# Transformer layer with differential and stick-breaking attention and squared-ReLU MLP

A Trainium2 kernel in Tile, and a series of changes to it. Each change is traced through the code, then its result is given.

The kernel streams every weight matrix in chunks through `wpool`. `issue_conv` splits each half chunk into a float32r high part on ScalarE and a remainder on VectorE, and `products_acc` or `products_T` runs three products per block into PSUM accumulators. `run_jobs` walks the job list in order, calls the hooks that prepare the transposed activations and the norm factors, and advances the generators in `side`, which do rotary embedding, both kinds of attention and the head norms between projection jobs. The factors of the first norm, the head norms and the final norm come from `Ln` and `Exp` on ScalarE followed by one Newton step on VectorE; the MLP norm enters squared and needs only `nc.vector.reciprocal`. The factors of the first norm and of the MLP norm are applied after the projections. Tile derives all semaphores from the order in which the code writes and reads each tile. The last output group of the MLP is finished one token tile at a time by `finish_tokens`, which also stores the result.

## The inputs

The reference program's inputs, by name, type and shape:

~~~text
x: float32 [1, 256, 2048]
ln1: float32 [1, 2048]
w_in: float32 [1, 2048, 6144]
lambda_q1: float32 [1, 64]
lambda_k1: float32 [1, 64]
lambda_q2: float32 [1, 64]
lambda_k2: float32 [1, 64]
diff_head_norm: float32 [1, 128]
sb_head_norm: float32 [1, 128]
w_out: float32 [1, 2048, 2048]
ln2: float32 [1, 2048]
w_mlp_in: float32 [1, 2048, 8192]
w_mlp_out: float32 [1, 8192, 2048]
ln_f: float32 [2048]
~~~

## The kernel

This version passes the check below.

~~~python
import math
from collections import deque
from contextlib import ExitStack
import concourse.bass as bass
import concourse.tile as tile
from concourse import mybir
from concourse.masks import make_identity
from concourse._compat import with_exitstack
F32 = mybir.dt.float32
F32R = mybir.dt.float32r
BF16 = mybir.dt.bfloat16
AF = mybir.ActivationFunctionType
ALU = mybir.AluOpType
AX = mybir.AxisListType
PSUM = bass.MemoryType.PSUM
P = 128
S = 256
D = 2048
DFF = 4 * D
NT = S // P
KT = D // P
NB = 512
CK = 4
HK = 2
HG = 4
EPS = 1e-6
NEG = -1e30
BIG = 3.0e38
LAM_INIT = 0.8 - 0.6 * math.exp(-0.3 * 0)
W_BUFS = 3
S_BUFS = 4
AHEAD = 3
@with_exitstack
def tile_hybrid_layer(
    ctx: ExitStack,
    tc: tile.TileContext,
    x: bass.AP,
    ln1: bass.AP,
    w_in: bass.AP,
    lambda_q1: bass.AP,
    lambda_k1: bass.AP,
    lambda_q2: bass.AP,
    lambda_k2: bass.AP,
    diff_head_norm: bass.AP,
    sb_head_norm: bass.AP,
    w_out: bass.AP,
    ln2: bass.AP,
    w_mlp_in: bass.AP,
    w_mlp_out: bass.AP,
    ln_f: bass.AP,
    rope: bass.AP,
    out: bass.AP,
):
    nc = tc.nc
    nc.scalar.preload_act_table_set("natural_log_exp_and_others")
    cpool = ctx.enter_context(tc.tile_pool(name="cpool", bufs=1))
    wpool = ctx.enter_context(tc.tile_pool(name="wpool", bufs=W_BUFS))
    spool = ctx.enter_context(tc.tile_pool(name="spool", bufs=S_BUFS))
    apool = ctx.enter_context(tc.tile_pool(name="apool", bufs=16))
    tiny = ctx.enter_context(tc.tile_pool(name="tiny", bufs=4))
    x_v = x[0].rearrange("(t p) c -> p t c", p=P)
    xt = [cpool.tile([P, NT, NB], F32, tag=f"x{nb}", name=f"x{nb}") for nb in range(4)]
    rows1 = cpool.tile([KT, P], F32, name="rows1")
    rows2 = cpool.tile([KT + 2, P], F32, name="rows2")
    lamv = cpool.tile([P, 4, 64], F32, name="lamv")
    rope_t = cpool.tile([P, NT, 2, 16], F32, name="rope_t")
    def small_loads():
        nc.sync.dma_start(rows2[0:KT, :], ln2[0].rearrange("(k p) -> k p", p=P))
        nc.sync.dma_start(rows2[KT:KT + 1, :], diff_head_norm)
        nc.sync.dma_start(rows2[KT + 1:KT + 2, :], sb_head_norm)
        nc.sync.dma_start(rope_t, rope)
        for i, l in enumerate((lambda_q1, lambda_k1, lambda_q2, lambda_k2)):
            nc.sync.dma_start(lamv[:, i, :], l[0].partition_broadcast(P))
    ident = cpool.tile([P, P], F32, name="ident")
    make_identity(nc, ident)
    one_c = cpool.tile([P, 1], F32, name="one_c")
    nc.vector.memset(one_c, 1.0)
    eps_c = cpool.tile([P, 1], F32, name="eps_c")
    nc.vector.memset(eps_c, EPS)
    three_c = cpool.tile([P, 1], F32, name="three_c")
    nc.vector.memset(three_c, 3.0)
    identb = cpool.tile([P, P], BF16, name="identb")
    nc.gpsimd.tensor_copy(identb, ident)
    negtri = cpool.tile([P, P], F32, name="negtri")
    nc.gpsimd.memset(negtri, -1.0)
    nc.gpsimd.affine_select(out=negtri, in_=negtri, compare_op=ALU.is_ge, fill=0.0,
                            base=0, pattern=[[-1, P]], channel_multiplier=1)
    negone = cpool.tile([P, P], F32, name="negone")
    nc.gpsimd.memset(negone, -1.0)
    dmask = cpool.tile([P, 2 * P], BF16, name="dmask")
    smask = cpool.tile([P, 2 * P], BF16, name="smask")
    nc.gpsimd.memset(dmask, 0.0)
    nc.gpsimd.memset(smask, 0.0)
    for seg in (0, 1):
        sl = dmask[:, seg * P:(seg + 1) * P]
        nc.gpsimd.affine_select(out=sl, in_=sl, compare_op=ALU.is_ge, fill=NEG,
                                base=0, pattern=[[-1, P]], channel_multiplier=1)
        sl = smask[:, seg * P:(seg + 1) * P]
        nc.gpsimd.affine_select(out=sl, in_=sl, compare_op=ALU.is_ge, fill=NEG,
                                base=-1, pattern=[[1, P]], channel_multiplier=-1)
    negtri_r = cpool.tile([P, P], F32R, name="negtri_r")
    nc.vector.tensor_copy(negtri_r, negtri)
    def rsqrt_mean(ss, n, width, name, r):
        v = tiny.tile([P, n], F32, tag=f"v{n}", name=f"v_{name}")
        nc.vector.tensor_scalar(v, ss, 1.0 / width, EPS, op0=ALU.mult, op1=ALU.add)
        vc = tiny.tile([P, n], F32, tag=f"vc{n}", name=f"vc_{name}")
        nc.vector.tensor_scalar_min(vc, v, BIG)
        lv = tiny.tile([P, n], F32, tag=f"lv{n}", name=f"lv_{name}")
        nc.scalar.activation(lv, vc, AF.Ln)
        r0 = tiny.tile([P, n], F32, tag=f"r0{n}", name=f"r0_{name}")
        nc.scalar.activation(r0, lv, AF.Exp, scale=-0.5)
        a = tiny.tile([P, n], F32, tag=f"a{n}", name=f"a_{name}")
        nc.vector.scalar_tensor_tensor(a, vc, -0.5, r0, op0=ALU.mult, op1=ALU.mult)
        nc.vector.tensor_tensor(a, a, r0, op=ALU.mult)
        nc.vector.scalar_tensor_tensor(a, a, 1.5, r0, op0=ALU.add, op1=ALU.mult)
        nc.vector.scalar_tensor_tensor(r, v, BIG, a, op0=ALU.is_le, op1=ALU.mult)
    def split_pair(dst, ps, g, per_kt):
        if per_kt:
            for j in range(HK):
                pj = ps[:, j * S:(j + 1) * S]
                nc.scalar.activation(dst[:, j, 0, :], pj, AF.Copy, scale=g[:, j:j + 1])
                nc.vector.scalar_tensor_tensor(dst[:, j, 1, :], pj, g[:, j:j + 1],
                                               dst[:, j, 0, :].bitcast(F32),
                                               op0=ALU.mult, op1=ALU.subtract)
        else:
            pv = ps.rearrange("p (k s) -> p k s", k=HK)
            nc.scalar.activation(dst[:, :, 0, :], pv, AF.Copy, scale=g)
            nc.vector.scalar_tensor_tensor(dst[:, :, 1, :], pv, g,
                                           dst[:, :, 0, :].bitcast(F32),
                                           op0=ALU.mult, op1=ALU.subtract)
    jobs = []
    chunks = []
    def add_chunk(view, products, after=None, pools=None):
        c = len(chunks)
        chunks.append(view)
        nh = CK // HK
        for h in range(nh):
            jobs.append((c, h, products, after if h == nh - 1 else None, pools))
    wt = {}
    sp = {}
    state = {"dma": 0, "conv": 0, "job": 0}
    def issue_dma():
        c = state["dma"]
        if c < len(chunks):
            t = wpool.tile([P, CK, NB], F32, tag="w", name=f"w{c}")
            if c == 0:
                for h in range(2):
                    cs = slice(h * S, (h + 1) * S)
                    nc.sync.dma_start(xt[0][:, :, cs], x_v[:, :, cs])
                    if h == 0:
                        nc.sync.dma_start(rows1, ln1[0].rearrange("(k p) -> k p", p=P))
                    nc.sync.dma_start(t[:, h * HK:(h + 1) * HK, :], chunks[0][:, h * HK:(h + 1) * HK, :])
            else:
                if c < len(xt):
                    nc.sync.dma_start(xt[c], x_v[:, :, c * NB:(c + 1) * NB])
                nc.sync.dma_start(t, chunks[c])
            if c == 1:
                small_loads()
            wt[c] = t
            state["dma"] += 1
    def issue_conv():
        i = state["conv"]
        if i >= len(jobs):
            return
        c, h, _, _, pools = jobs[i]
        state["conv"] += 1
        if c is None:
            return
        w = wt[c][:, h * HK:(h + 1) * HK, :]
        ph, pl = pools or ((spool, "wh"), (spool, "wl"))
        wh = ph[0].tile([P, HK, NB], F32R, tag=ph[1], name=f"wh{i}")
        for j in (range(HK) if i == 0 else (slice(0, HK),)):
            state["wh"] = nc.scalar.copy(wh[:, j], w[:, j])
        wl = pl[0].tile([P, HK, NB], F32R, tag=pl[1], name=f"wl{i}")
        for j in (range(HK) if i == 0 else (slice(0, HK),)):
            state["wl"] = nc.vector.tensor_tensor(wl[:, j], w[:, j], wh[:, j].bitcast(F32), op=ALU.subtract)
        sp[i] = (wh, wl)
        if h == CK // HK - 1:
            del wt[c]
            issue_dma()
    side = deque()
    hooks = {}
    def tick(n=2):
        for task in list(side)[:n]:
            try:
                next(task)
            except StopIteration:
                side.remove(task)
    def run_jobs(upto, nside=2):
        while state["job"] < upto:
            i = state["job"]
            if i in hooks:
                hooks[i]()
            while state["conv"] < min(i + 1 + (AHEAD if i >= 6 else 1), len(jobs)):
                issue_conv()
            c, h, products, after, _ = jobs[i]
            products(h, *sp.pop(i, (None, None)))
            if after is not None:
                after()
            tick(nside)
            state["job"] += 1
    def products_acc(get_acc, act, k0, first, last):
        def f(h, wh, wl):
            acc = get_acc()
            for j in range(HK):
                kt = k0 + h * HK + j
                a = act(kt)
                for t in range(NT):
                    st = slice(t * P, (t + 1) * P)
                    s0 = first and h == 0 and j == 0
                    s1 = last and h == CK // HK - 1 and j == HK - 1
                    nc.tensor.matmul(acc[t], a[:, 0, st], wh[:, j, :], start=s0, stop=False)
                    nc.tensor.matmul(acc[t], a[:, 0, st], wl[:, j, :], start=False, stop=False)
                    state["mm"] = nc.tensor.matmul(acc[t], a[:, 1, st], wh[:, j, :], start=False, stop=s1)
        return f
    def products_T(get_acc, act, k0, done):
        def f(h, wh, wl):
            acc = get_acc()
            for i in range(NB // P):
                fs = slice(i * P, (i + 1) * P)
                for j in range(HK):
                    kt = k0 + h * HK + j
                    a = act(kt)
                    nc.tensor.matmul(acc[i], wh[:, j, fs], a.rearrange("p a s -> p (a s)"),
                                     start=kt == 0, stop=False, skip_group_check=True)
                    state["mm"] = nc.tensor.matmul(acc[i][:, S:2 * S], wl[:, j, fs], a[:, 0, :],
                                                   start=False, stop=kt == KT - 1, skip_group_check=True)
                if kt == KT - 1:
                    done(i)
        return f
    xs = [None] * (KT // HK)
    mixT = [None] * (KT // HK)
    def act_xs(kt):
        return xs[kt // HK][:, kt % HK]
    def act_mix(kt):
        return mixT[kt // HK][:, kt % HK]
    ps_acc = ctx.enter_context(tc.tile_pool(name="ps_acc", bufs=4, space=PSUM))
    ps_tp = ctx.enter_context(tc.tile_pool(name="ps_tp", bufs=1, space=PSUM))
    attn = ExitStack()
    ap_ = attn.enter_context(tc.tile_pool(name="attn", bufs=2))
    ps_sc = attn.enter_context(tc.tile_pool(name="ps_sc", bufs=1, space=PSUM))
    ps_o = attn.enter_context(tc.tile_pool(name="ps_o", bufs=1, space=PSUM))
    def norm_columns(rows, n, name):
        gps = ps_sc.tile([P, n], F32, tag="sc", name=f"ps_{name}")
        nc.tensor.transpose(gps, rows, ident[:n, :n])
        g = cpool.tile([P, n], F32, name=name)
        nc.vector.tensor_copy(g, gps)
        return g
    gT = {}
    ghd = cpool.tile([P, 1], F32, name="ghd")
    neglam = cpool.tile([P, 1], F32, name="neglam")
    ss1 = cpool.tile([P, NT, 4], F32, name="ss1")
    rstd1 = cpool.tile([P, NT], F32, name="rstd1")
    rstd_dq = cpool.tile([P, NT], F32, name="rstd_dq")
    rstd_row = {k: cpool.tile([P, S], F32, name=f"rstd_row_{k}") for k in ("sq", "sk")}
    def sumsq(dst, src, name):
        junk = cpool.tile([P, NB], F32, tag="junk", name=f"junk_{name}")
        nc.scalar.activation(junk, src, AF.Square, accum_out=dst)
    def x_columns(nb):
        def f():
            if nb == 0:
                gT[1] = norm_columns(rows1, KT, "g1T")
            for p2 in (2 * nb, 2 * nb + 1):
                pool, tag = ((ps_tp, "tp"), (ps_o, "o"))[p2 % 2]
                tp = pool.tile([P, HK * S], F32, tag=tag, name=f"xtp{p2}")
                for j in range(HK):
                    kt = p2 * HK + j
                    for t in range(NT):
                        nc.tensor.transpose(tp[:, j * S + t * P:j * S + (t + 1) * P],
                                            xt[nb][:, t, (kt % 4) * P:(kt % 4 + 1) * P], ident)
                xs[p2] = apool.tile([P, HK, 2, S], F32R, tag="act", name=f"xs{p2}")
                split_pair(xs[p2], tp, gT[1][:, p2 * HK:(p2 + 1) * HK], True)
        return f
    for nb in range(4):
        hooks[max(0, 2 * nb - 1)] = x_columns(nb)
    def x_norm():
        for nb in range(4):
            for t in range(NT):
                sumsq(ss1[:, t, nb:nb + 1], xt[nb][:, t, :], f"x{nb}{t}")
        ss1t = tiny.tile([P, NT], F32, tag="sst", name="ss1t")
        nc.vector.tensor_reduce(ss1t, ss1, axis=AX.X, op=ALU.add)
        rsqrt_mean(ss1t, NT, D, "rstd1", rstd1)
        nc.vector.tensor_scalar_mul(rstd_dq, rstd1, 64.0 ** -0.5)
        dg = ap_.tile([P, NT, P], F32, tag="on", name="rstd_diag", bufs=1)
        for t in range(NT):
            nc.vector.tensor_scalar_mul(dg[:, t, :], ident, rstd1[:, t:t + 1])
        rp = ps_sc.tile([P, S], F32, tag="sc", name="rstd_row_ps")
        nc.tensor.matmul(rp, negone, dg.rearrange("p t s -> p (t s)"), start=True, stop=True)
        nc.vector.tensor_scalar_mul(rstd_row["sk"], rp, -1.0)
        nc.vector.tensor_scalar_mul(rstd_row["sq"], rp, -(128.0 ** -0.5))
    def parameters():
        g = norm_columns(rows2, KT + 2, "g2T")
        gT[2] = g
        nc.vector.tensor_scalar_mul(ghd, g[:, KT:KT + 1], 1.0 - LAM_INIT)
        lamp = cpool.tile([P, 2, 64], F32, name="lamp")
        nc.vector.tensor_tensor(lamp, lamv[:, 0::2, :], lamv[:, 1::2, :], op=ALU.mult)
        lams = cpool.tile([P, 2], F32, name="lams")
        nc.vector.tensor_reduce(lams, lamp, axis=AX.X, op=ALU.add)
        lame = cpool.tile([P, 2], F32, name="lame")
        nc.scalar.activation(lame, lams, AF.Exp)
        nc.vector.scalar_tensor_tensor(neglam, lame[:, 1:2], -LAM_INIT, lame[:, 0:1],
                                       op0=ALU.add, op1=ALU.subtract)
    def x_norm_parameters():
        with ExitStack() as st:
            st.enter_context(tc.issue_after(state["wh"].ins))
            st.enter_context(tc.issue_after(state["wl"].ins))
            st.enter_context(tc.issue_after(state["mm"].ins))
            x_norm()
            parameters()
    hooks[6] = x_norm_parameters
    grp = {}
    def prep_task(kind):
        src = grp[kind, "src"]
        v = src.rearrange("p t (g c) -> p t g c", c=64)
        cs = rope_t[:, :, 0:1, :]
        sn = rope_t[:, :, 1:2, :]
        ro = ap_.tile([P, NT, 8, 16], F32, tag="ro", name=f"ro_{kind}", bufs=1)
        rs = ap_.tile([P, NT, 8, 16], F32, tag="rs", name=f"rs_{kind}", bufs=1)
        for t in range(NT):
            nc.vector.tensor_tensor(ro[:, t, :, 0:8], v[:, t, :, 8:16],
                                    sn[:, t, :, 0:8].broadcast_to([P, 8, 8]), op=ALU.mult)
            nc.vector.tensor_tensor(ro[:, t, :, 8:16], v[:, t, :, 0:8],
                                    sn[:, t, :, 8:16].broadcast_to([P, 8, 8]), op=ALU.mult)
            nc.vector.tensor_tensor(rs[:, t], v[:, t, :, 0:16],
                                    cs[:, t].broadcast_to([P, 8, 16]), op=ALU.mult)
            nc.vector.tensor_tensor(v[:, t, :, 0:16], ro[:, t], rs[:, t], op=ALU.add)
        yield
        dst = ap_.tile([P, HG, S], F32, tag="qkT", name=f"T_{kind}", bufs=4)
        for hp in range(HG // 2):
            tp = ps_tp.tile([P, 2 * S], F32, tag="tp", name=f"tp_{kind}_{hp}")
            for hh in range(2):
                h = hp * 2 + hh
                for t in range(NT):
                    nc.tensor.transpose(tp[:, hh * S + t * P:hh * S + (t + 1) * P],
                                        src[:, t, h * P:(h + 1) * P], ident)
            yield
            nc.vector.tensor_copy(dst[:, hp * 2:hp * 2 + 2, :],
                                  tp.rearrange("p (h s) -> p h s", h=2))
        grp[kind] = dst
    def finish_pair(o, g, kt2, name):
        ov = o.rearrange("p (g c) -> p g c", c=P)
        sq = ap_.tile([P, 4, P], F32, tag="sq", name=f"sq_{name}", bufs=1)
        nc.scalar.activation(sq, ov, AF.Square)
        ss = tiny.tile([P, 4], F32, tag="hss", name=f"hss_{name}")
        nc.vector.tensor_reduce(ss, sq, axis=AX.X, op=ALU.add)
        r = tiny.tile([P, 4], F32, tag="hr", name=f"hr_{name}")
        rsqrt_mean(ss, 4, P, name, r)
        on = ap_.tile([P, 4, P], F32, tag="on", name=f"on_{name}", bufs=1)
        nc.vector.tensor_tensor(on, ov, r.unsqueeze(2).broadcast_to([P, 4, P]), op=ALU.mult)
        yield
        tp = ps_tp.tile([P, 2 * S], F32, tag="tp", name=f"mtp_{name}")
        for i in range(4):
            nc.tensor.transpose(tp[:, i * P:(i + 1) * P], on[:, i, :], ident)
        yield
        mixT[kt2] = apool.tile([P, HK, 2, S], F32R, tag="act", name=f"mixT{kt2}")
        split_pair(mixT[kt2], tp, g, False)
    def diff_task(gi):
        while f"dk{gi}" not in grp:
            yield
        qT, kT, v = grp[f"dq{gi}"], grp[f"dk{gi}"], grp[f"dv{gi}", "src"]
        for h in range(HG):
            nm = f"d{gi}{h}"
            sc = ps_sc.tile([P, 2, 512], F32, tag="sc", name=f"sc_{nm}")
            for m in range(2):
                dm = slice(m * 64, (m + 1) * 64)
                nc.tensor.matmul(sc[:, m, P:3 * P], identb, dmask, start=True, stop=False,
                                 skip_group_check=True)
                nc.tensor.matmul(sc[:, m, 0:S], qT[dm, h, P:S], kT[dm, h, 0:S],
                                 start=False, stop=False, skip_group_check=True)
                nc.tensor.matmul(sc[:, m, S:S + P], qT[dm, h, 0:P], kT[dm, h, 0:P],
                                 start=False, stop=True, skip_group_check=True)
            yield
            nm4 = tiny.tile([P, 2, 2], F32, tag="nmax", name=f"nmax_{nm}")
            nc.vector.tensor_reduce(nm4[:, 1, :], sc[:, :, 0:S], axis=AX.X, op=ALU.max, negate=True)
            nc.vector.tensor_reduce(nm4[:, 0, :], sc[:, :, S:S + P], axis=AX.X, op=ALU.max, negate=True)
            e = ap_.tile([P, 2, 3 * P], F32, tag="e", name=f"e_{nm}", bufs=3)
            es = tiny.tile([P, 2, 2], F32, tag="es", name=f"es_{nm}")
            segs = {1: slice(0, S), 0: slice(S, S + P)}
            for qt in (1, 0):
                for m in range(2):
                    nc.scalar.activation(e[:, m, segs[qt]], sc[:, m, segs[qt]], AF.Exp,
                                         bias=nm4[:, qt, m:m + 1],
                                         accum_out=es[:, qt, m:m + 1])
            er = tiny.tile([P, 2, 2], F32, tag="er", name=f"er_{nm}")
            nc.vector.reciprocal(er, es)
            nc.vector.tensor_scalar_mul(er[:, :, 1], er[:, :, 1], neglam)
            w = e[:, 0, :]
            for qt in (1, 0):
                s = segs[qt]
                nc.vector.tensor_scalar_mul(e[:, 1, s], e[:, 1, s], er[:, qt, 1:2])
                nc.vector.scalar_tensor_tensor(w[:, s], w[:, s], er[:, qt, 0:1], e[:, 1, s],
                                               op0=ALU.mult, op1=ALU.add)
            yield
            tp = ps_tp.tile([P, 2 * S], F32, tag="tp", name=f"wtp_{nm}")
            for i in range(3):
                nc.tensor.transpose(tp[:, i * P:(i + 1) * P], w[:, i * P:(i + 1) * P], ident)
            wT = ap_.tile([P, 3 * P], F32, tag="wT", name=f"wT_{nm}")
            nc.scalar.copy(wT, tp[:, :3 * P])
            yield
            if h % 2 == 0:
                o = ps_o.tile([P, 512], F32, tag="o", name=f"o_{nm}")
            pv_products(o, h, [wT[:, S:S + P]], [wT[:, 0:P], wT[:, P:S]], v)
            if h % 2 == 1:
                yield
                yield from finish_pair(o, ghd, (gi * HG + h) // 2, nm)
    def pv_products(o, h, lhs0, lhs1, v):
        for qt, lhs in ((0, lhs0), (1, lhs1)):
            c0 = ((h % 2) * 2 + qt) * P
            for kb, l in enumerate(lhs):
                nc.tensor.matmul(o[:, c0:c0 + P], l, v[:, kb, h * P:(h + 1) * P],
                                 start=kb == 0, stop=kb == len(lhs) - 1)
    def sb_task(gi):
        while f"sk{gi}" not in grp:
            yield
        qT, kT = grp[f"sq{gi}"], grp[f"sk{gi}"]
        for hp in range(HG // 2):
            nm = f"s{gi}{hp}"
            sc = ps_sc.tile([P, 2, 512], F32, tag="sc", name=f"sc_{nm}")
            for hh in range(2):
                h = hp * 2 + hh
                nc.tensor.matmul(sc[:, hh, P:3 * P], identb, smask, start=True, stop=False,
                                 skip_group_check=True)
                for i, (kb, qt) in enumerate(((0, 1), (0, 0), (1, 1))):
                    nc.tensor.matmul(sc[:, hh, i * P:(i + 1) * P], kT[:, h, kb * P:(kb + 1) * P],
                                     qT[:, h, qt * P:(qt + 1) * P],
                                     start=False, stop=False, skip_group_check=True)
            yield
            z = sc[:, :, :3 * P]
            t = ap_.tile([P, 2, 3 * P], F32, tag="e", name=f"t_{nm}", bufs=3)
            nc.scalar.activation(t, z, AF.Abs)
            nc.scalar.activation(t, t, AF.Exp, scale=-1.0)
            nc.scalar.activation(t, t, AF.Ln, bias=one_c)
            nc.vector.scalar_tensor_tensor(t, z, 0.0, t, op0=ALU.max, op1=ALU.add)
            th = ap_.tile([P, 2, 3 * P], F32R, tag="th", name=f"th_{nm}", bufs=1)
            tl = ap_.tile([P, 2, 3 * P], F32R, tag="tl", name=f"tl_{nm}", bufs=1)
            nc.scalar.copy(th, t)
            nc.vector.tensor_tensor(tl, t, th.bitcast(F32), op=ALU.subtract)
            yield
            yield
            for hh in range(2):
                nc.tensor.matmul(sc[:, hh, 0:P], negone, t[:, hh, 2 * P:3 * P],
                                 start=False, stop=False, skip_group_check=True)
                nc.tensor.matmul(sc[:, hh, 0:3 * P], negtri_r, th[:, hh, :],
                                 start=False, stop=False, skip_group_check=True)
                nc.tensor.matmul(sc[:, hh, 0:3 * P], negtri_r, tl[:, hh, :],
                                 start=False, stop=True, skip_group_check=True)
            yield
            a = ap_.tile([P, 2, 3 * P], F32, tag="e", name=f"a_{nm}", bufs=3)
            nc.scalar.activation(a, z, AF.Exp)
            while (f"sv{gi}", "src") not in grp:
                yield
            yield
            v = grp[f"sv{gi}", "src"]
            o = ps_o.tile([P, 512], F32, tag="o", name=f"o_{nm}")
            for hh in range(2):
                pv_products(o, hp * 2 + hh, [a[:, hh, P:2 * P]], [a[:, hh, 0:P], a[:, hh, 2 * P:3 * P]], v)
            yield
            yield from finish_pair(o, gT[2][:, KT + 1:KT + 2], KT // HK // 2 + (gi * HG + hp * 2) // 2, nm)
    cols = {"dq": 0, "dk": 1024, "dv": 2048, "sq": 3072, "sk": 4096, "sv": 5120}
    order = [f"{k}{g}" for g2 in ("d", "s") for g in range(2) for k in (g2 + "q", g2 + "k", g2 + "v")]
    def proj_T_block(kind):
        c0 = cols[kind[:2]] + int(kind[2]) * NB
        acc = {}
        dst = {}
        def get_acc():
            if not acc:
                for i in range(HG):
                    acc[i] = ps_acc.tile([P, NB], F32, tag="acc", name=f"acc_{kind}{i}")
                dst[0] = ap_.tile([P, HG, S], F32, tag="qkT", name=f"T_{kind}", bufs=4)
            return acc
        def done(i):
            t1 = ap_.tile([P, S], F32, tag="t1", name=f"t1_{kind}{i}", bufs=1)
            nc.scalar.copy(t1, acc[i][:, S:2 * S])
            nc.vector.tensor_tensor(t1, acc[i][:, 0:S], t1, op=ALU.add)
            nc.vector.tensor_tensor(dst[0][:, i, :], t1, rstd_row[kind[:2]], op=ALU.mult)
        def after():
            grp[kind] = dst[0]
            if kind[1] == "k":
                side.append(sb_task(int(kind[2])))
        for c in range(KT // CK):
            view = w_in[0, c * CK * P:(c + 1) * CK * P, c0:c0 + NB].rearrange("(k p) n -> p k n", p=P)
            add_chunk(view, products_T(get_acc, act_xs, c * CK, done), after if c == KT // CK - 1 else None)
    def proj_block(kind):
        c0 = cols[kind[:2]] + int(kind[2]) * NB
        acc = {}
        def get_acc():
            if not acc:
                for t in range(NT):
                    acc[t] = ps_acc.tile([P, NB], F32, tag="acc", name=f"acc_{kind}{t}")
            return acc
        def after():
            isv = kind[1] == "v"
            dst = ap_.tile([P, NT, NB], F32, tag="v" if isv else "qk", name=f"src_{kind}",
                           bufs=2)
            sc_ = rstd_dq if kind[1] == "q" else rstd1
            for t in range(NT):
                nc.scalar.activation(dst[:, t, :], acc[t], AF.Copy, scale=sc_[:, t:t + 1])
            grp[kind, "src"] = dst
            if not isv:
                side.append(prep_task(kind))
            if kind[:2] == "dv":
                side.append(diff_task(int(kind[2])))
        for c in range(KT // CK):
            view = w_in[0, c * CK * P:(c + 1) * CK * P, c0:c0 + NB].rearrange("(k p) n -> p k n", p=P)
            add_chunk(view, products_acc(get_acc, act_xs, c * CK, c == 0, c == KT // CK - 1),
                      after if c == KT // CK - 1 else None)
    for kind in order:
        (proj_T_block if kind[:2] in ("sq", "sk") else proj_block)(kind)
    n_proj = len(jobs)
    oacc = {}
    def get_oacc(nb):
        def f():
            if nb not in oacc:
                oacc[nb] = [ps_acc.tile([P, NB], F32, tag="acc", name=f"oacc{nb}{t}") for t in range(NT)]
            return oacc[nb]
        return f
    ss2 = cpool.tile([P, NT, 4], F32, name="ss2")
    xs2 = [None] * (KT // HK)
    def x2_task(nb):
        for p2 in range(nb * 2, nb * 2 + 2):
            tp = ps_tp.tile([P, HK * S], F32, tag="tp", name=f"x2tp{p2}")
            for j in range(HK):
                kt = p2 * HK + j
                for t in range(NT):
                    nc.tensor.transpose(tp[:, j * S + t * P:j * S + (t + 1) * P],
                                        xt[nb][:, t, (kt % 4) * P:(kt % 4 + 1) * P], ident)
            yield
            xs2[p2] = apool.tile([P, HK, 2, S], F32R, tag="act", name=f"xs2_{p2}")
            split_pair(xs2[p2], tp, gT[2][:, p2 * HK:(p2 + 1) * HK], True)
    def oafter(nb):
        def f():
            for t in range(NT):
                nc.vector.tensor_tensor(xt[nb][:, t, :], xt[nb][:, t, :], oacc[nb][t], op=ALU.add)
            side.append(x2_task(nb))
            for t in range(NT):
                sumsq(ss2[:, t, nb:nb + 1], xt[nb][:, t, :], f"x2{nb}{t}")
        return f
    def out_chunk(nb, c):
        view = w_out[0, c * CK * P:(c + 1) * CK * P, nb * NB:(nb + 1) * NB].rearrange("(k p) n -> p k n", p=P)
        last = c == KT // CK - 1
        add_chunk(view, products_acc(get_oacc(nb), act_mix, c * CK, c == 0, last),
                  oafter(nb) if last else None)
    for nb in (0, 1):
        for c in range(KT // CK - 1):
            out_chunk(nb, c)
    n_out0 = len(jobs)
    for nb in (0, 1):
        out_chunk(nb, KT // CK - 1)
    for nb in (2, 3):
        for c in range(KT // CK):
            out_chunk(nb, c)
    n_out = len(jobs)
    mlp = {"n": 0}
    def act_xs2(kt):
        while xs2[kt // HK] is None:
            tick()
        return xs2[kt // HK][:, kt % HK]
    def bank(name):
        i = mlp["n"] % 7
        mlp["n"] += 1
        pool = mlp["ps"] if i < 3 else ps_acc
        return pool.tile([P, NB], F32, tag="acc", name=name)
    FQ = 4
    FG = DFF // FQ // NB
    aT = {}
    ss3 = cpool.tile([P, NT, 5], F32, name="ss3")
    rs2 = {}
    def in_group(q, g):
        f0 = (q * FG + g) * NB
        acc = {}
        def get_acc():
            if not acc:
                for i in range(NB // P):
                    acc[i] = bank(f"ia{q}{g}{i}")
            return acc
        def evacuate(i):
            nm = f"{q}{g}{i}"
            kt = g * 4 + i
            if i % 2 == 0:
                pair = apool.tile([P, HK, 2, S], F32R, tag="act", name=f"aT{nm}")
                aT[q, kt // 2] = pair
            pair = aT[q, kt // 2]
            t1 = mlp["sb"].tile([P, S], F32, tag="t1", name=f"t1_{nm}")
            nc.scalar.copy(t1, acc[i][:, S:2 * S])
            s = mlp["sb"].tile([P, S], F32, tag="s", name=f"s_{nm}")
            nc.vector.tensor_tensor(s, acc[i][:, 0:S], t1, op=ALU.add)
            nc.vector.scalar_tensor_tensor(s, s, 0.0, s, op0=ALU.max, op1=ALU.mult)
            nc.scalar.copy(pair[:, i % 2, 0, :], s)
            nc.vector.tensor_tensor(pair[:, i % 2, 1, :], s, pair[:, i % 2, 0, :].bitcast(F32),
                                    op=ALU.subtract)
        for c in range(KT // CK):
            view = w_mlp_in[0, c * CK * P:(c + 1) * CK * P, f0:f0 + NB].rearrange("(k p) n -> p k n", p=P)
            add_chunk(view, products_T(get_acc, act_xs2, c * CK, evacuate))
    def out_group(q, nb):
        acc = {}
        def get_acc():
            if not acc:
                for t in range(NT):
                    acc[t] = bank(f"ma{q}{nb}{t}")
            return acc
        def act(kt):
            return aT[q, kt // 2][:, kt % 2]
        def after():
            for t in range(NT):
                residual(nb, t, acc[t], slice(0, NB))
                if q == FQ - 1:
                    square_sum(nb, t, slice(0, NB), nb)
                    nc.vector.tensor_tensor(xt[nb][:, t, :], xt[nb][:, t, :],
                                            lnf_t[:, nb * NB:(nb + 1) * NB], op=ALU.mult)
        r0 = q * (DFF // FQ)
        views = [w_mlp_out[0, r0 + c * CK * P:r0 + (c + 1) * CK * P,
                           nb * NB:(nb + 1) * NB].rearrange("(k p) n -> p k n", p=P)
                 for c in range(KT // CK)]
        if (q, nb) != (FQ - 1, 3):
            for c in range(KT // CK):
                add_chunk(views[c], products_acc(get_acc, act, c * CK, c == 0, c == KT // CK - 1),
                          after if c == KT // CK - 1 else None)
            return
        kept = {}
        half = NB // 2
        def passes(o, t, cs, kt, w):
            a = act(kt)
            wh, wl = w
            st = slice(t * P, (t + 1) * P)
            j = kt % HK
            nc.tensor.matmul(o, a[:, 0, st], wh[:, j, cs], start=kt == 0, stop=False)
            nc.tensor.matmul(o, a[:, 0, st], wl[:, j, cs], start=False, stop=False)
            nc.tensor.matmul(o, a[:, 1, st], wh[:, j, cs], start=False, stop=kt == KT - 1)
        def first_token_tile(c):
            def f(h, wh, wl):
                kept[c * (CK // HK) + h] = (wh, wl)
                for j in range(HK):
                    passes(get_acc()[0], 0, slice(0, NB), c * CK + h * HK + j, (wh, wl))
            return f
        def first_done():
            residual(nb, 0, acc[0], slice(0, NB))
            base = square_base(0, nb)
            square_sum(nb, 0, slice(0, NB), nb)
            finish_tokens(0, base)
        def second_token_tile(hc):
            def f(h, wh, wl):
                o = acc[1] if hc == 0 else bank("ma_last")
                cs = slice(hc * half, (hc + 1) * half)
                for kt in range(KT):
                    passes(o[:, :half], 1, cs, kt, kept[kt // HK])
                residual(nb, 1, o[:, :half], cs)
                if hc == 1:
                    base = square_base(1, nb + 1)
                square_sum(nb, 1, cs, nb + hc)
                if hc == 1:
                    finish_tokens(1, base)
            return f
        act_tag = (apool, "act")
        for c in range(KT // CK):
            add_chunk(views[c], first_token_tile(c), first_done if c == KT // CK - 1 else None,
                      (act_tag, act_tag) if c < 2 else None)
        for hc in range(2):
            jobs.append((None, 0, second_token_tile(hc), None, None))
    def residual(nb, t, acc, cs):
        y = xt[nb][:, t, cs]
        nc.vector.scalar_tensor_tensor(y, acc, rs2["r"][:, t:t + 1], y, op0=ALU.mult, op1=ALU.add)
    def square_sum(nb, t, cs, i):
        y = xt[nb][:, t, cs]
        junk = cpool.tile([P, NB], F32, tag="junk", name=f"junk3{nb}{t}{i}")
        nc.scalar.activation(junk[:, cs], y, AF.Square, accum_out=ss3[:, t, i:i + 1])
    def square_base(t, n):
        b = tiny.tile([P, 1], F32, tag="sqb", name=f"sqb{t}")
        nc.vector.tensor_reduce(b, ss3[:, t, 0:n], axis=AX.X, op=ALU.add)
        return b
    def finish_tokens(t, base):
        last = ss3[:, t, 3 + t:4 + t]
        vm = tiny.tile([P, 1], F32, tag="fvm", name=f"fvm{t}")
        nc.vector.tensor_scalar(vm, last, base, BIG, op0=ALU.add, op1=ALU.min)
        lv = tiny.tile([P, 1], F32, tag="flv", name=f"flv{t}")
        nc.scalar.activation(lv, vm, AF.Ln, bias=eps_c, scale=1.0 / D)
        r0 = tiny.tile([P, 1], F32, tag="fr0", name=f"fr0{t}")
        nc.scalar.activation(r0, lv, AF.Exp, scale=-0.5)
        v = tiny.tile([P, 1], F32, tag="fv", name=f"fv{t}")
        nc.vector.tensor_scalar(v, vm, 1.0 / D, EPS, op0=ALU.mult, op1=ALU.add)
        ok = tiny.tile([P, 1], F32, tag="fok", name=f"fok{t}")
        nc.vector.tensor_scalar(ok, vm, BIG, -0.5, op0=ALU.is_lt, op1=ALU.mult)
        a = tiny.tile([P, 1], F32, tag="fa", name=f"fa{t}")
        nc.vector.tensor_tensor(a, v, r0, op=ALU.mult)
        nc.vector.scalar_tensor_tensor(a, a, r0, three_c, op0=ALU.mult, op1=ALU.subtract)
        rf = cpool.tile([P, 1], F32, tag=f"rf{t}", name=f"rf{t}")
        nc.vector.scalar_tensor_tensor(rf, a, r0, ok, op0=ALU.mult, op1=ALU.mult)
        o_v = out[0, t * P:(t + 1) * P, :]
        h = NB // 2
        pieces = [(nc.vector, 0, 0, h), (nc.scalar, 1, 0, NB), (nc.vector, 0, h, NB), (nc.vector, 2, 0, NB),
                  (nc.vector, 3, 0, NB)]
        for eng, nb, c0, c1 in pieces:
            y = xt[nb][:, t, c0:c1]
            cs = slice(nb * NB + c0, nb * NB + c1)
            if nb == 3:
                nc.vector.scalar_tensor_tensor(y, y, rf, lnf_t[:, cs], op0=ALU.mult, op1=ALU.mult)
            elif eng is nc.scalar:
                nc.scalar.activation(y, y, AF.Copy, scale=rf)
            else:
                nc.vector.tensor_scalar_mul(y, y, rf)
            (nc.scalar if eng is nc.scalar else nc.sync).dma_start(o_v[:, cs], y)
    for q in range(FQ):
        for g in range(FG):
            in_group(q, g)
        for nb in range(4):
            out_group(q, nb)
    for _ in range(W_BUFS):
        issue_dma()
    run_jobs(n_out0)
    while any(m is None for m in mixT):
        tick()
    attn.close()
    mlp["sb"] = ctx.enter_context(tc.tile_pool(name="mlp_sb", bufs=3))
    mlp["ps"] = ctx.enter_context(tc.tile_pool(name="mlp_ps", bufs=3, space=PSUM))
    lnf_t = mlp["sb"].tile([P, D], F32, tag="lnf", name="lnf_t", bufs=1)
    nc.sync.dma_start(lnf_t, ln_f.partition_broadcast(P))
    run_jobs(n_out)
    ss2t = cpool.tile([P, NT], F32, name="ss2t")
    nc.vector.tensor_reduce(ss2t, ss2, axis=AX.X, op=ALU.add)
    rr2 = cpool.tile([P, NT], F32, name="rr2")
    nc.vector.tensor_scalar(rr2, ss2t, 1.0 / D, EPS, op0=ALU.mult, op1=ALU.add)
    nc.vector.reciprocal(rr2, rr2)
    rs2["r"] = rr2
    run_jobs(len(jobs))
def _rope_table():
    import numpy as np
    inv = np.float32(500000.0) ** (-np.arange(0, 16, 2, dtype=np.float32) / np.float32(16))
    ang = np.arange(S, dtype=np.float32)[:, None] * inv.astype(np.float32)[None, :]
    c, s = np.cos(ang.astype(np.float64)), np.sin(ang.astype(np.float64))
    t = np.stack([np.concatenate([c, c], 1), np.concatenate([-s, s], 1)], 1).astype(np.float32)
    return np.ascontiguousarray(t.reshape(NT, P, 2, 16).transpose(1, 0, 2, 3))
_INS = ['x', 'ln1', 'w_in', 'lambda_q1', 'lambda_k1', 'lambda_q2', 'lambda_k2', 'diff_head_norm',
        'sb_head_norm', 'w_out', 'ln2', 'w_mlp_in', 'w_mlp_out', 'ln_f']
_OUTS = [((1, 256, 2048), 'float32')]
def kernel(**inputs):
    import numpy as _np
    import concourse.bacc as _bacc
    import concourse.tile as _tile
    from concourse import mybir as _mybir
    from concourse.bass_utils import run_bass_kernel_spmd as _run
    nc = _bacc.Bacc("TRN2", target_bir_lowering=False, num_devices=1)
    arrays, args = {}, []
    tensors = [(name, inputs[name]) for name in _INS] + [("rope", _rope_table())]
    for name, a in tensors:
        a = _np.ascontiguousarray(a)
        arrays[f"in_{name}_dram"] = a
        args.append(nc.dram_tensor(f"in_{name}_dram", a.shape, _mybir.dt.from_np(a.dtype), kind="ExternalInput").ap())
    for i, (shape, dtype) in enumerate(_OUTS):
        dt = _mybir.dt.from_np(_np.dtype(dtype))
        args.append(nc.dram_tensor(f"out_{i}_dram", shape, dt, kind="ExternalOutput").ap())
    with _tile.TileContext(nc, schedule_with_timeline_sim=True) as tc:
        tile_hybrid_layer(tc, *args)
    r = _run(nc, [arrays], core_ids=[0])
    got = tuple(r.results[0][f"out_{i}_dram"] for i in range(len(_OUTS)))
    return got[0]
~~~

## The check

Each version is built for the chip and then run in the instruction-level simulator with its race detector on. The run must end, and the outputs must be finite and agree with the reference within bounds. A version can fail by a data race (a PSUM bank conflict among them), a semaphore race, a deadlock, NaN or inf, wrong values, a read of memory that it has not written, or a refusal by the build. The simulator fills memory that was never written with NaN and refuses most reads of bytes that still belong to an earlier tile. Tile gives a tile its slot at its first write; tiles of one tag take their slots in the order in which the code first writes them, while other ready work may be reordered; a deadlock over slots is found when the kernel is built.

## Change 1, to the kernel above

~~~diff
--- before.py
+++ after.py
@@ -24,8 +24,12 @@
 HK = 2
 HG = 4
 EPS = 1e-6
+TINY = 1e-36
 NEG = -1e30
 BIG = 3.0e38
+FMAX = 3.4028235e38
+LN_IN = 2.0 ** -64
+LN_OUT = -32.0 * math.log(2.0)
 LAM_INIT = 0.8 - 0.6 * math.exp(-0.3 * 0)
 W_BUFS = 3
 S_BUFS = 4
@@ -76,7 +80,9 @@
     one_c = cpool.tile([P, 1], F32, name="one_c")
     nc.vector.memset(one_c, 1.0)
     eps_c = cpool.tile([P, 1], F32, name="eps_c")
-    nc.vector.memset(eps_c, EPS)
+    nc.vector.memset(eps_c, EPS * LN_IN)
+    lnout_c = cpool.tile([P, 1], F32, name="lnout_c")
+    nc.vector.memset(lnout_c, LN_OUT)
     three_c = cpool.tile([P, 1], F32, name="three_c")
     nc.vector.memset(three_c, 3.0)
     identb = cpool.tile([P, P], BF16, name="identb")
@@ -248,7 +254,9 @@
         return g
     gT = {}
     ghd = cpool.tile([P, 1], F32, name="ghd")
-    neglam = cpool.tile([P, 1], F32, name="neglam")
+    lamc = cpool.tile([P, 2], F32, name="lamc")
+    epsc = cpool.tile([P, 1], F32, name="epsc")
+    mostc = cpool.tile([P, 1], F32, name="mostc")
     ss1 = cpool.tile([P, NT, 4], F32, name="ss1")
     rstd1 = cpool.tile([P, NT], F32, name="rstd1")
     rstd_dq = cpool.tile([P, NT], F32, name="rstd_dq")
@@ -298,8 +306,17 @@
         nc.vector.tensor_reduce(lams, lamp, axis=AX.X, op=ALU.add)
         lame = cpool.tile([P, 2], F32, name="lame")
         nc.scalar.activation(lame, lams, AF.Exp)
+        neglam = cpool.tile([P, 1], F32, name="neglam")
         nc.vector.scalar_tensor_tensor(neglam, lame[:, 1:2], -LAM_INIT, lame[:, 0:1],
                                        op0=ALU.add, op1=ALU.subtract)
+        size = cpool.tile([P, 1], F32, name="lamsize")
+        nc.vector.scalar_tensor_tensor(size, neglam, -1.0, neglam, op0=ALU.mult, op1=ALU.max)
+        nc.vector.tensor_scalar_max(size, size, 1.0)
+        c = lamc[:, 0:1]
+        nc.vector.reciprocal(c, size)
+        nc.vector.tensor_tensor(lamc[:, 1:2], neglam, c, op=ALU.mult)
+        nc.vector.scalar_tensor_tensor(epsc, c, EPS, c, op0=ALU.mult, op1=ALU.mult)
+        nc.vector.scalar_tensor_tensor(mostc, c, FMAX, c, op0=ALU.mult, op1=ALU.mult)
     def x_norm_parameters():
         with ExitStack() as st:
             st.enter_context(tc.issue_after(state["wh"].ins))
@@ -337,14 +354,14 @@
             nc.vector.tensor_copy(dst[:, hp * 2:hp * 2 + 2, :],
                                   tp.rearrange("p (h s) -> p h s", h=2))
         grp[kind] = dst
-    def finish_pair(o, g, kt2, name):
+    def finish_pair(o, g, kt2, name, **norm):
         ov = o.rearrange("p (g c) -> p g c", c=P)
         sq = ap_.tile([P, 4, P], F32, tag="sq", name=f"sq_{name}", bufs=1)
         nc.scalar.activation(sq, ov, AF.Square)
         ss = tiny.tile([P, 4], F32, tag="hss", name=f"hss_{name}")
         nc.vector.tensor_reduce(ss, sq, axis=AX.X, op=ALU.add)
         r = tiny.tile([P, 4], F32, tag="hr", name=f"hr_{name}")
-        rsqrt_mean(ss, 4, P, name, r)
+        rsqrt_mean(ss, 4, P, name, r, **norm)
         on = ap_.tile([P, 4, P], F32, tag="on", name=f"on_{name}", bufs=1)
         nc.vector.tensor_tensor(on, ov, r.unsqueeze(2).broadcast_to([P, 4, P]), op=ALU.mult)
         yield
@@ -383,7 +400,7 @@
                                          accum_out=es[:, qt, m:m + 1])
             er = tiny.tile([P, 2, 2], F32, tag="er", name=f"er_{nm}")
             nc.vector.reciprocal(er, es)
-            nc.vector.tensor_scalar_mul(er[:, :, 1], er[:, :, 1], neglam)
+            nc.vector.tensor_tensor(er, er, lamc.unsqueeze(1).broadcast_to([P, 2, 2]), op=ALU.mult)
             w = e[:, 0, :]
             for qt in (1, 0):
                 s = segs[qt]
~~~

The change adds range constants, fills `eps_c` with `EPS * LN_IN`, scales both differential softmax weights by `lamc`, and lets `finish_pair` forward keyword arguments to `rsqrt_mean`. Two things are to be checked: whether differential heads scaled by `lamc` match the reference under the `EPS` that `rsqrt_mean` adds, and whether `finish_tokens` gets a correct `rf` from the new `eps_c` with its `Ln` scale at `1.0 / D`.

`lamc` holds c = 1/max(1, |neglam|) and neglam·c, and `lamc.unsqueeze(1).broadcast_to([P, 2, 2])` lays them along the last axis of `er`, the softmax index m. Both weights, hence the head, are scaled by c. `rsqrt_mean` then forms c·o/sqrt(c²·ms + EPS), which equals o/sqrt(ms + EPS/c²). For |neglam| up to 1, c is 1 and nothing moves. For larger |neglam| the scaled weights sum to c·(1 + neglam); this nears zero only when c is near 1, where the unscaled head cancels equally. Otherwise c²·ms is on the scale of averaged v², which for v of order one is far above 1e-6. `finish_pair` is called without keywords, so `**norm` is empty and the unchanged `rsqrt_mean` signature fits.

`eps_c` becomes 1e-6·2^-64 = 5.4e-26, a normal float32, read only in `finish_tokens`. There `r0` is (vm/D)^-0.5, while `v` still adds the literal `EPS`. With δ = 1e-6·D/vm, `rf` = 0.5·r0·(3 − v·r0²) differs from the exact factor by 3δ²/8, about 4e-7 even at a mean square of 1e-3. The final norm therefore keeps its value.

Verdict: it passes the check.

Result: the version passed the check.

## Change 2, on top of change 1

~~~diff
--- before.py
+++ after.py
@@ -26,10 +26,10 @@
 EPS = 1e-6
 TINY = 1e-36
 NEG = -1e30
-BIG = 3.0e38
+BIG = 2.0 ** 95
 FMAX = 3.4028235e38
-LN_IN = 2.0 ** -64
-LN_OUT = -32.0 * math.log(2.0)
+LN_IN = 2.0 ** -32
+LN_OUT = -16.0 * math.log(2.0)
 LAM_INIT = 0.8 - 0.6 * math.exp(-0.3 * 0)
 W_BUFS = 3
 S_BUFS = 4
@@ -106,20 +106,19 @@
                                 base=-1, pattern=[[1, P]], channel_multiplier=-1)
     negtri_r = cpool.tile([P, P], F32R, name="negtri_r")
     nc.vector.tensor_copy(negtri_r, negtri)
-    def rsqrt_mean(ss, n, width, name, r):
+    def rsqrt_mean(ss, n, width, name, r, eps=EPS, most=FMAX):
         v = tiny.tile([P, n], F32, tag=f"v{n}", name=f"v_{name}")
-        nc.vector.tensor_scalar(v, ss, 1.0 / width, EPS, op0=ALU.mult, op1=ALU.add)
-        vc = tiny.tile([P, n], F32, tag=f"vc{n}", name=f"vc_{name}")
-        nc.vector.tensor_scalar_min(vc, v, BIG)
+        nc.vector.tensor_scalar(v, ss, 1.0 / width, eps, op0=ALU.mult, op1=ALU.add)
+        nc.vector.tensor_scalar(v, v, TINY, BIG, op0=ALU.max, op1=ALU.min)
         lv = tiny.tile([P, n], F32, tag=f"lv{n}", name=f"lv_{name}")
-        nc.scalar.activation(lv, vc, AF.Ln)
+        nc.scalar.activation(lv, v, AF.Ln, scale=LN_IN)
         r0 = tiny.tile([P, n], F32, tag=f"r0{n}", name=f"r0_{name}")
-        nc.scalar.activation(r0, lv, AF.Exp, scale=-0.5)
+        nc.scalar.activation(r0, lv, AF.Exp, scale=-0.5, bias=lnout_c)
         a = tiny.tile([P, n], F32, tag=f"a{n}", name=f"a_{name}")
-        nc.vector.scalar_tensor_tensor(a, vc, -0.5, r0, op0=ALU.mult, op1=ALU.mult)
+        nc.vector.scalar_tensor_tensor(a, v, -0.5, r0, op0=ALU.mult, op1=ALU.mult)
         nc.vector.tensor_tensor(a, a, r0, op=ALU.mult)
         nc.vector.scalar_tensor_tensor(a, a, 1.5, r0, op0=ALU.add, op1=ALU.mult)
-        nc.vector.scalar_tensor_tensor(r, v, BIG, a, op0=ALU.is_le, op1=ALU.mult)
+        nc.vector.scalar_tensor_tensor(r, ss, most, a, op0=ALU.is_le, op1=ALU.mult)
     def split_pair(dst, ps, g, per_kt):
         if per_kt:
             for j in range(HK):
~~~

The change sets `BIG` to 2^95 and `LN_IN` to 2^-32, and rewrites `rsqrt_mean` with a two-sided clamp, scaled `Ln`, biased `Exp`, and a test of `ss` against `most`. Two things are to be checked: whether `finish_tokens`, with its own lines unedited, gets a correct `rf` from the new `eps_c` and `BIG`, and whether `rsqrt_mean` returns the reference's factor for every `ss` it receives.

`eps_c` is now 1e-6·2^-32 = 2.3e-16, so `lv` in `finish_tokens` is the logarithm of vm/D, and `r0` is its inverse root. `v` adds `EPS` in full, and `rf` = 0.5·r0·(3 − v·r0²). With δ = 1e-6·D/vm the relative error is 3δ²/8, about 4e-7 at a mean square of 1e-3. `BIG` limits the sum of 2048 squares to 2^95, an rms of 4.4e12, so for ordinary activations `ok` stays −0.5.

In `rsqrt_mean` the exponent is −0.5·(ln v − 32·ln 2) − 16·ln 2 = −0.5·ln v, so the two scalings cancel. The Trainium skill's page "ScalarE: Activation LUTs" gives `exp` up to 165 ULP, about 2e-5; the Newton lines turn a relative error e into 1.5·e². `v` is at least 1e-6, so `TINY` never binds. The upper clamp needs an rms of 2.0e14: differential weights scaled by `lamc` sum in magnitude to at most 2, stick-breaking ones to at most 1, v is a projection of normalised rows, and an `x` of ordinary size is far below it. A finite `ss` passes `is_le` against `FMAX`, so `r` is the Newton result.

Verdict: it passes the check.

Result: the version passed the check.

## Change 3, to the kernel above

~~~diff
--- before.py
+++ after.py
@@ -246,7 +246,8 @@
         g = cpool.tile([P, n], F32, name=name)
         nc.vector.tensor_copy(g, gps)
         return g
-    gT = {}
+    g1T = norm_columns(rows1, KT, "g1T")
+    g2T = {}
     ghd = cpool.tile([P, 1], F32, name="ghd")
     neglam = cpool.tile([P, 1], F32, name="neglam")
     ss1 = cpool.tile([P, NT, 4], F32, name="ss1")
@@ -258,8 +259,6 @@
         nc.scalar.activation(junk, src, AF.Square, accum_out=dst)
     def x_columns(nb):
         def f():
-            if nb == 0:
-                gT[1] = norm_columns(rows1, KT, "g1T")
             for p2 in (2 * nb, 2 * nb + 1):
                 pool, tag = ((ps_tp, "tp"), (ps_o, "o"))[p2 % 2]
                 tp = pool.tile([P, HK * S], F32, tag=tag, name=f"xtp{p2}")
@@ -269,7 +268,7 @@
                         nc.tensor.transpose(tp[:, j * S + t * P:j * S + (t + 1) * P],
                                             xt[nb][:, t, (kt % 4) * P:(kt % 4 + 1) * P], ident)
                 xs[p2] = apool.tile([P, HK, 2, S], F32R, tag="act", name=f"xs{p2}")
-                split_pair(xs[p2], tp, gT[1][:, p2 * HK:(p2 + 1) * HK], True)
+                split_pair(xs[p2], tp, g1T[:, p2 * HK:(p2 + 1) * HK], True)
         return f
     for nb in range(4):
         hooks[max(0, 2 * nb - 1)] = x_columns(nb)
@@ -290,7 +289,7 @@
         nc.vector.tensor_scalar_mul(rstd_row["sq"], rp, -(128.0 ** -0.5))
     def parameters():
         g = norm_columns(rows2, KT + 2, "g2T")
-        gT[2] = g
+        g2T[0] = g
         nc.vector.tensor_scalar_mul(ghd, g[:, KT:KT + 1], 1.0 - LAM_INIT)
         lamp = cpool.tile([P, 2, 64], F32, name="lamp")
         nc.vector.tensor_tensor(lamp, lamv[:, 0::2, :], lamv[:, 1::2, :], op=ALU.mult)
@@ -455,7 +454,7 @@
             for hh in range(2):
                 pv_products(o, hp * 2 + hh, [a[:, hh, P:2 * P]], [a[:, hh, 0:P], a[:, hh, 2 * P:3 * P]], v)
             yield
-            yield from finish_pair(o, gT[2][:, KT + 1:KT + 2], KT // HK // 2 + (gi * HG + hp * 2) // 2, nm)
+            yield from finish_pair(o, g2T[0][:, KT + 1:KT + 2], KT // HK // 2 + (gi * HG + hp * 2) // 2, nm)
     cols = {"dq": 0, "dk": 1024, "dv": 2048, "sq": 3072, "sk": 4096, "sv": 5120}
     order = [f"{k}{g}" for g2 in ("d", "s") for g in range(2) for k in (g2 + "q", g2 + "k", g2 + "v")]
     def proj_T_block(kind):
@@ -526,7 +525,7 @@
                                         xt[nb][:, t, (kt % 4) * P:(kt % 4 + 1) * P], ident)
             yield
             xs2[p2] = apool.tile([P, HK, 2, S], F32R, tag="act", name=f"xs2_{p2}")
-            split_pair(xs2[p2], tp, gT[2][:, p2 * HK:(p2 + 1) * HK], True)
+            split_pair(xs2[p2], tp, g2T[0][:, p2 * HK:(p2 + 1) * HK], True)
     def oafter(nb):
         def f():
             for t in range(NT):
~~~

The change moves the `norm_columns` call on `rows1` out of the first `x_columns` hook to the point where `gT` was created, and replaces `gT` by `g1T` and `g2T`. Two things are to be checked: whether `rows1` is written by its `dma_start` ahead of the transpose that fills `g1T`, and whether `parameters` sets `g2T[0]` before `sb_task` and `x2_task` read it.

`g1T = norm_columns(rows1, KT, "g1T")` runs while `tile_hybrid_layer` is still defining its helpers. It emits `nc.tensor.transpose(gps, rows, ident[:n, :n])`, which reads `rows1`. The only write of `rows1` is `nc.sync.dma_start(rows1, ...)` in `issue_dma` under `c == 0`, and the first call of `issue_dma` is the loop over `W_BUFS` near the end of the function. Tile derives dependencies from code order, so the transpose has no writer to wait for, and the later load is ordered behind it as a write after a read. The transpose thus reads 16 rows of 128 that nothing has filled. The simulator holds NaN there, and all 128 × 16 entries of `ps_g1T` take it.

`parameters` runs from `hooks[6]`, inside the first projection block of 8 jobs. `sb_task` is appended after `sk0`, the eighth block, and `x2_task` after the projections, so `g2T[0]` is set before both. That place holds, but `ps_g1T` is already NaN when `norm_columns` copies it with `nc.vector.tensor_copy(g, gps)`.

Verdict: it produces NaN or inf.

Result: the version produced NaN or inf.

~~~text
NonfiniteError: ps_g1T_130 has 2048 nan elements, 100%
~~~
